# A change to a kernel

A Trainium2 kernel in Tile for eight cores. Each change is traced through the code before it is run; then its result is given, and at the end why.

## The inputs

From the reference program:

~~~python
D_MODEL = 1024
BATCH = 1
SEQ = 512
DEPTH = 1
CHUNK = 64
Q_BLOCK = 128
FOX_HEADS = 6
FOX_HEAD_DIM = 64
FOX_WIDTH = FOX_HEADS * FOX_HEAD_DIM
FOX_FORGET_BIAS_MEAN = 3.0
HGRN_HEADS = 4
HGRN_KEY_DIM = 128
HGRN_VAL_DIM = 96
HGRN_KEY_WIDTH = HGRN_HEADS * HGRN_KEY_DIM
HGRN_VAL_WIDTH = HGRN_HEADS * HGRN_VAL_DIM
CONV_CH = 256
CONV_WIDTH = 31
N_BRANCH = 3
BRANCH_WIDTH = FOX_WIDTH + HGRN_VAL_WIDTH + CONV_CH
D_FF = 2816
FFN_CONV_WIDTH = 3
EPS = 1e-6
IN_SIZES = (FOX_WIDTH, FOX_WIDTH, FOX_WIDTH, FOX_HEADS,
            HGRN_KEY_WIDTH, HGRN_KEY_WIDTH, HGRN_VAL_WIDTH, HGRN_VAL_WIDTH,
            CONV_CH, CONV_CH, N_BRANCH * D_MODEL)
IN_WIDTH = sum(IN_SIZES)
IN_SPLITS = tuple(int(v) for v in np.cumsum(IN_SIZES)[:-1])
kernel_name = "hybrid_fox_hgrn2_conformer_gated_trunk"
_first_inputs = setup_float32
_narrow_inputs = setup_float32
~~~

The reference program's inputs, by name, type and shape, before any split over the cores:

~~~text
x: bfloat16 [1, 512, 1024]
norm_mix_g: bfloat16 [1, 1024]
w_in: bfloat16 [1, 1024, 6534]
fox_forget_b: bfloat16 [1, 6]
fox_q_norm_g: bfloat16 [1, 64]
fox_k_norm_g: bfloat16 [1, 64]
hgrn_lb_logits: bfloat16 [1, 512]
hgrn_out_norm_g: bfloat16 [1, 96]
conv_dw_w: bfloat16 [1, 31, 256]
conv_dw_b: bfloat16 [1, 256]
conv_norm_g: bfloat16 [1, 256]
conv_norm_b: bfloat16 [1, 256]
gate_b: bfloat16 [1, 3072]
w_branch: bfloat16 [1, 1024, 1024]
w_out: bfloat16 [1, 1024, 1024]
norm_ffn_g: bfloat16 [1, 1024]
w_up: bfloat16 [1, 1024, 5632]
ffn_dw_w: bfloat16 [1, 3, 2816]
ffn_dw_b: bfloat16 [1, 2816]
w_down: bfloat16 [1, 2816, 1024]
~~~

## The kernel

This version passes the check below. Parts that the changes do not touch are left out, as marked.

~~~python
from contextlib import ExitStack
import numpy as np
import ml_dtypes
from concourse import mybir, bass
AF = mybir.ActivationFunctionType
ALU = mybir.AluOpType
AX = mybir.AxisListType
BF = mybir.dt.bfloat16
F32 = mybir.dt.float32
G = [list(range(8))]
EPS = 1e-6
PSUM = bass.MemoryType.PSUM
def input_shard_spec():
    return {}
def _consts():
    r = np.arange(128)
    u, t = r[:, None], r[None, :]
    ident = (u == t).astype(np.float32)
    dl, mk = [], []
    for h in (64, 32, 16, 8, 4, 2, 1):
        mid = (t // (2 * h)) * (2 * h) + h
        right = t >= mid
        dl.append(np.where(right, (u >= mid) & (u <= t), (u > t) & (u < mid)))
        mk.append((u // (2 * h) == t // (2 * h)) & (u % (2 * h) < h) & (t % (2 * h) >= h))
    dl.append(u <= t)
    mk.append(u == t)
    suf = u > t
    ones = np.ones((128, 128))
    neg = np.where(t > u, -1e30, 0.0)
    bd = np.tile(np.eye(32), (4, 1))
    a = np.concatenate([ident, suf, ones, neg, bd] + dl, 1).astype(ml_dtypes.bfloat16)
    m = np.concatenate(mk, 1).astype(ml_dtypes.bfloat16)
    f = np.concatenate([(u <= t), ones], 1).astype(np.float32)
    flags = np.zeros((8, 128), np.float32)
    flags[1::2] = 1.0
    return a, m, f, flags
def kernel(tc, ins, outs):
    nc = tc.nc
    out = outs[0]
    pid = nc.partition_id()
# ... lines 41 to 46 stand in the diff
    d_a = nc.inline_tensor(ca_, name="const_a")
    d_m = nc.inline_tensor(cm_, name="const_m")
    d_f = nc.inline_tensor(cf_, name="const_f")
    d_fl = nc.inline_tensor(cfl_, name="const_fl")
    V, S, T, P = nc.vector, nc.scalar, nc.tensor, nc.gpsimd
    def rsq(o, i, eps):
        S.activation(o, i, AF.Ln, bias=eps)
        S.activation(o, o, AF.Exp, scale=-0.5)
    def sig_log(o, x, e):
        S.activation(e, x, AF.Abs)
        S.activation(e, e, AF.Exp, scale=-1.0)
        S.activation(e, e, AF.Ln, bias=1.0)
        V.scalar_tensor_tensor(o, x, 0.0, e, ALU.min, ALU.subtract)
    def tt(o, a, b, op):
        return V.tensor_tensor(o, a, b, op)
    with tc.sbuf_pool(name="main", bufs=1) as sb:
        def tl(shape, dt, name, tag=None, bufs=1):
            return sb.tile(shape, dt, name=name, tag=tag or name, bufs=bufs)
        gsend, grecv = tl([128, 8, 192], BF, "gsend"), tl([128, 8, 192], BF, "grecv")
# ... lines 66 to 71 stand in the diff
        osend = [tl([64, 256], BF, f"osend{i}") for i in range(4)]
        orecv = [tl([64, 8, 256], BF, f"orecv{i}") for i in range(4)]
        SP = nc.sync
        E = mybir.EngineType
        stack = ExitStack()
# ... lines 77 to 83 stand in the diff
        c_id = tl([128, 128], BF, "c_id")
        c_a = tl([128, 3 * 128 + 32 + 1024], BF, "c_a")
# ... lines 86 to 92 stand in the diff
        wcol = tl([128, 8], BF, "wcol")
        cb = tl([32, 1], BF, "cb")
        gb = tl([128, 3], BF, "gb")
        lng, lnb = tl([128, 2], BF, "lng"), tl([128, 2], BF, "lnb")
        gffn = tl([128, 8], BF, "gffn")
        xm = tl([64, 1024], BF, "xm")
        wba, wbb, wbc = tl([128, 3, 1024], BF, "wba"), tl([96, 4, 1024], BF, "wbb"), tl([128, 2, 1024], BF, "wbc")
        wout = tl([128, 8, 1024], BF, "wout")
        wdn = tl([128, 3, 1024], BF, "wdn")
        MT = [(0, 128), (128, 128), (256, 96)]
        fw, fbb = tl([128, 3, 3], BF, "fw"), tl([128, 3], BF, "fbb")
        epst = tl([128, 1], F32, "epst")
        U = tl([128, 552], BF, "U")
        aug = tl([128, 4, 2, 66], BF, "aug")
        gcol = tl([66, 1], F32, "gcol")
        zero = tl([128, 512], BF, "zero")
        id2 = tl([64, 64], BF, "id2")
# ... lines 110 to 131 stand in the diff
        SP.dma_start(out=wbc[:], in_=wb[768:1024, :].rearrange("(k p) c -> p k c", p=128))
        SP.dma_start(out=wba[:], in_=wb[0:384, :].rearrange("(k p) c -> p k c", p=128))
        SP.dma_start(out=wbb[:], in_=wb[384:768, :].rearrange("(k p) c -> p k c", p=96))
        for i in range(2):
            SP.dma_start(out=wout[:, 4 * i:4 * i + 4, :],
                         in_=ins["w_out"][0].rearrange("(k p) c -> p k c", p=128)[:, 4 * i:4 * i + 4, :])
        gmf = tl([128, 8], F32, "gmf")
        V.memset(zero[:], 0.0)
        P.dma_start(out=fb[:], in_=ins["fox_forget_b"][0:1, bass.ds(ha, 1)].to_broadcast([128, 1]))
        P.memset(wcol[96:128, :], 0.0)
        for q in range(4):
            n = 8 if q < 3 else 7
            P.dma_start(out=wcol[32 * q:32 * q + 32, 0:n],
                        in_=ins["conv_dw_w"][0, 8 * q:8 * q + n, bass.ds(pid * 32, 32)].rearrange("m c -> c m"))
# ... lines 146 to 152 stand in the diff
        P.dma_start(out=gho[:], in_=ins["hgrn_out_norm_g"][0:1, :].rearrange("a p -> p a"))
        P.dma_start(out=gb[:], in_=ins["gate_b"][0, bass.ds(pid * 384, 384)].rearrange("(n p) -> p n", p=128))
        P.dma_start(out=lng[:], in_=ins["conv_norm_g"][0].rearrange("(k p) -> p k", p=128))
        P.dma_start(out=lnb[:], in_=ins["conv_norm_b"][0].rearrange("(k p) -> p k", p=128))
        P.dma_start(out=gffn[:], in_=ins["norm_ffn_g"][0].rearrange("(k p) -> p k", p=128))
        ident = c_id[:]
        dsuf = c_a[:, 0:128]
        ones = c_a[:, 128:256]
        negm = c_a[:, 256:384]
        bd = c_a[:, 384:416]
        dlev = c_a[:, 416:1440]
        V.memset(epst[:], EPS)
        V.memset(aug[:, :, 0, 64:66], 1.0)
# ... lines 166 to 173 stand in the diff
                inc = cc.remote_dma_broadcast_einops(dst, src, remote_sem=sems[i], **kw)
# ... lines 175 to 181 stand in the diff
                def sm(dt=F32):
                    return psm.tile([128, 512 if dt == F32 else 1024], dt, tag="sm", name="sm")
                def warm(n, N=512):
# ... lines 185 to 191 stand in the diff
                    if dve:
# ... lines 193 to 223 stand in the diff
                sumsq(1, True)
                sumsq(2)
                rsq(ssq[1][:], ssq[1][:], epst[:])
# ... lines 227 to 277 stand in the diff
                    eng.tensor_tensor(ks[i], Eb[i][:, 0:7, :], kb.unsqueeze(1).to_broadcast([128, 7, 128]), ALU.mult)
                def h_qs(i, eng):
                    qb = qT_h[:, i * 128:(i + 1) * 128]
                    eng.tensor_tensor(qs[i], Eb[i], qb.unsqueeze(1).to_broadcast([128, 8, 128]), ALU.mult)
                def h_score(i):
                    qb = qT_h[:, i * 128:(i + 1) * 128]
                    kb = kT_h[:, i * 128:(i + 1) * 128]
                    pa = big()
                    for l in range(8):
                        if l < 7:
                            T.matmul(pa[:, l * 128:(l + 1) * 128], ks[i][:, l, :], qs[i][:, l, :], start=True, stop=True)
                        else:
                            T.matmul(pa[:, l * 128:(l + 1) * 128], kb, qb, start=True, stop=True)
# ... lines 291 to 368 stand in the diff
                        T.transpose(ptr[0:66, a * 512 + t * 128:a * 512 + (t + 1) * 128], aug[:, t, a, :], ident)
# ... lines 370 to 375 stand in the diff
                    N = (qt + 1) * 128
                    ps = sm()
                    T.matmul(ps[:, 0:N], qT[:, qt * 128:N], kT[:, 0:N], start=True, stop=False)
                    T.matmul(ps[:, qt * 128:N], ident, negm, start=False, stop=True)
                    V.tensor_reduce(nm[qt][:], ps[:, 0:N], AX.X, ALU.max, negate=True)
                    Pr = tl([128, 512], BF, f"Pr{qt}")
                    S.activation(Pr[:, 0:N], ps[:, 0:N], AF.Exp, bias=nm[qt][:], accum_out=rsum[qt][:])
                    return Pr
                def at_t(qt, Pr):
                    N = (qt + 1) * 128
                    pp = sm(BF)
# ... lines 387 to 393 stand in the diff
                    po2 = sm()
                    for j in range(qt + 1):
                        T.matmul(po2[:, 0:64], PT[:, j * 128:(j + 1) * 128], vb[:, j, :], start=j == 0, stop=j == qt)
                    on = sb.tile([128, 64], BF, name="on", tag="on", bufs=2)
                    V.tensor_scalar(on[:], po2[:, 0:64], rsum[qt][:], None, ALU.mult)
                    return on
                def at_f(qt, on):
                    pot = sm(BF)
# ... lines 402 to 453 stand in the diff
                PT1 = at_t(1, Pr1)
# ... lines 455 to 494 stand in the diff
                tt(mu2[:], mu[:], mu[:], ALU.mult)
                var = tl([128, 64], F32, "var")
                V.scalar_tensor_tensor(var[:], pl[:, 64:128], 1.0 / 256.0, mu2[:], ALU.mult, ALU.subtract)
                V.tensor_scalar(var[:], var[:], 0.0, None, ALU.max)
                rsq(var[:], var[:], epst[:])
                yl = tl([128, 2, 64], F32, "yl")
                tt(yl[:], yc[:], mu[:].unsqueeze(1).to_broadcast([128, 2, 64]), ALU.subtract)
                tt(yl[:], yl[:], var[:].unsqueeze(1).to_broadcast([128, 2, 64]), ALU.mult)
                for i in range(2):
                    V.tensor_scalar(yl[:, i, :], yl[:, i, :], lng[:, i:i + 1], lnb[:, i:i + 1], ALU.mult, ALU.add)
                ye = tl([128, 2, 64], F32, "ye")
                yls = tl([128, 2, 64], F32, "yls")
                sig_log(yls[:], yl[:], ye[:])
                S.activation(yls[:], yls[:], AF.Exp)
# ... lines 509 to 514 stand in the diff
                gv = grecv[:].rearrange("p R (i r) -> p (R i) r", r=64)
                for n in (2, 0, 1):
                    S.activation(gt[:, 8 * n:8 * n + 8, :], gv[:, 8 * n:8 * n + 8, :], AF.Tanh, scale=0.5)
                S.preload_act_table_set("natural_log_exp_and_others")
                V.tensor_scalar(id2[:], ident[0:64, 0:64], 2.0, None, ALU.mult)
                ya = tl([128, 3, 64], BF, "ya")
                V.tensor_copy(ya[0:64, :, :], arecv[:, 0:6:2, :])
                V.tensor_copy(ya[64:128, :, :], arecv[:, 1:6:2, :])
                bsel = tl([96, 4, 64], BF, "bsel")
                tt(bsel[:], brecv[:, 0:8:2, :], brecv[:, 1:8:2, :], ALU.add)
                pC, pA, pB = ps8(), ps8(), ps8()
# ... lines 526 to 538 left out
                def gmul(o, n, pp, hs):
                    V.scalar_tensor_tensor(o[:, hs, :], gt[:, 8 * n + hs.start:8 * n + hs.stop, :], 1.0, v8(pp[:])[:, hs, :], ALU.add, ALU.mult)
                gmul(m1, 2, pC, slice(0, 8))
                gmul(m2, 0, pA, slice(0, 8))
                tt(m1[:], m1[:], m2[:], ALU.add)
                for h in range(2):
                    hs = slice(4 * h, 4 * h + 4)
                    gmul(m3, 1, pB, hs)
                    tt(mg[:, hs, :], m1[:, hs, :], m3[:, hs, :], ALU.add)
                pX = [ps8(), ps8()]
# ... lines 549 to 551 left out
                pS = ps8()
                def v4(ap):
                    return ap.rearrange("p (j r) -> p j r", j=4)
                for kh in range(2):
                    for j in range(8):
                        o_ = pX[j // 4][:, (j % 4) * 64:(j % 4 + 1) * 64]
                        if kh == 0:
                            T.matmul(o_, xm[:, j * 128:(j + 1) * 128], id2[:], start=j % 4 == 0, stop=False)
                        for k in range(4 * kh, 4 * kh + 4):
                            T.matmul(o_, wout[:, k, j * 128:(j + 1) * 128], mg[:, k, :], start=False, stop=k == 7 and j % 4 == 3)
                for h in range(2):
                    hs = slice(4 * h, 4 * h + 4)
                    S.activation(sq2[:, hs, :], v4(pX[h][:, 0:256]), AF.Square, scale=1.0 / 64.0)
                    V.scalar_tensor_tensor(x2g[:, hs, :], v4(pX[h][:, 0:256]), 0.5, gffn[:, hs].unsqueeze(2).to_broadcast([128, 4, 64]), ALU.mult, ALU.mult)
                    for j in range(4 * h, 4 * h + 4):
                        T.matmul(pS[:, 0:64], ones, sq2[:, j, :], start=j == 0, stop=j == 7)
                r2 = tl([128, 64], F32, "r2")
                rsq(r2[:], pS[:, 0:64], epst[:])
                S.preload_act_table_set("silu_and_others")
                for h in range(4):
                    tt(hsend[h][:], x2g[:, 2 * h:2 * h + 2, :], r2[:].unsqueeze(1).to_broadcast([128, 2, 64]), ALU.mult)
                    send(hrecv[h][:], hsend[h][:], 4 + h, repeat="R p j r -> S p R j r")
# ... lines 574 to 585 stand in the diff
                    return pd8.tile([128, 512], F32, tag="d", name="d")
                pgt = [ps9() for _ in range(3)]
                pvt = [ps9() for _ in range(3)]
                hid = tl([128, 3, 512], BF, "hid", "wz_h")
                def up(p_, w, m, ks_):
# ... lines 591 to 615 stand in the diff
                        for jj in range(2):
                            j = pc_ * 2 + jj
                            for m in ms:
                                n = MT[m][1]
                                T.matmul(pd[jj][:], wdn[0:n, m, j * 128:(j + 1) * 128], hid[0:n, m, :], start=m == 0, stop=m == 2)
                    for jj in range(2):
                        (V.tensor_copy if jj else S.copy)(dsend[pc_][:, :, jj, :], pd[jj][:].rearrange("p (s r) -> p s r", s=8))
                    send(drecv[pc_][:], dsend[pc_][:], 8 + pc_, rearrange="R p S j r -> S p R j r")
                w9 = ps9()
                for _ in range(3):
                    T.matmul(w9[:], zero[:, 0:128], zero[:], start=True, stop=True)
                for q in range(4):
                    pf = ps9()
                    for jq in range(2):
                        j = q * 2 + jq
                        o_ = pf[0:64, jq * 128:(jq + 1) * 128]
                        T.matmul(o_, x2b[:, j, :], ident, start=True, stop=False)
                        for r in range(8):
                            T.matmul(o_, drecv[q][:, r, jq, :], ident, start=False, stop=r == 7)
                    V.tensor_copy(osend[q][:], pf[0:64, 0:256])
                    send(orecv[q][:], osend[q][:], 12 + q, repeat="R p f -> S p R f")
                    SP.dma_start(out=out[0].rearrange("(R p) f -> p R f", p=64)[:, :, q * 256:(q + 1) * 256], in_=orecv[q][:])
        stack.close()
~~~

## The check

Each version is built for the chip and then run in the instruction-level simulator with its race detector on. The run must end, and the outputs must be finite and agree with the reference within bounds. A version can fail by a data race, a semaphore race, a deadlock, NaN or inf, wrong values, a read of memory that it has not written, or a refusal by the build. The simulator fills memory that was never written with NaN and refuses most reads of bytes that still belong to an earlier tile. Tile gives a tile its slot at its first write; tiles of one tag take their slots in the order in which the code first writes them, while other ready work may be reordered; a deadlock over slots is found when the kernel is built.

## Change 1, to the kernel above

~~~diff
--- before.py
+++ after.py
@@ -41,6 +41,7 @@
     half = pid % 2
     hb = pid // 2
     ha = pid % 6
+    prev = bass.ds(hb * 2, 1)
     x = ins["x"][0]
     w_in = ins["w_in"][0].rearrange("(k p) c -> p k c", p=128)
     ca_, cm_, cf_, cfl_ = _consts()
@@ -66,6 +67,7 @@
         csend, crecv = tl([32, 8, 64], BF, "csend"), tl([32, 8, 64], BF, "crecv")
         asend, arecv = tl([64, 8, 64], BF, "asend"), tl([64, 8, 64], BF, "arecv")
         bsend, brecv = tl([96, 8, 64], BF, "bsend"), tl([96, 8, 64], BF, "brecv")
+        ssend, srecv = tl([128, 96], BF, "ssend"), tl([128, 8, 96], BF, "srecv")
         hsend = [tl([128, 2, 64], BF, f"hsend{i}") for i in range(4)]
         hrecv = [tl([128, 8, 2, 64], BF, f"hrecv{i}") for i in range(4)]
         drecv = [tl([128, 8, 2, 64], BF, f"drecv{i}") for i in range(4)]
@@ -77,7 +79,8 @@
         stack.enter_context(tc.manual_schedule(engines={E.PE, E.Activation, E.DVE, E.SP, E.Pool}))
         xs = [tl([128, 1024], BF, f"xs{t}") for t in range(4)]
         wz_h = tl([128, 8, 224], BF, "wz_h")
-        wz_a = tl([128, 8, 257], BF, "wz_a")
+        wz_a = tl([128, 8, 192], BF, "wz_a")
+        wz_b = tl([128, 8, 65], BF, "wz_b")
         wz_q = tl([128, 8, 128], BF, "wz_q")
         wz_g = tl([128, 8, 96], BF, "wz_g")
         wz_gl = tl([128, 8, 384], BF, "wz_gl")
@@ -86,7 +89,7 @@
         c_m = tl([128, 8, 128], BF, "c_m")
         c_f = tl([128, 256], F32, "c_f")
         flag = tl([128, 1], F32, "flag")
-        gmix = tl([128, 8], BF, "gmix")
+        g8 = tl([8, 128], BF, "g8")
         gq, gk = tl([64, 1], BF, "gq"), tl([64, 1], BF, "gk")
         fb = tl([128, 1], BF, "fb")
         gho = tl([96, 1], BF, "gho")
@@ -110,22 +113,22 @@
         for t in range(4):
             S.dma_start(out=xs[t][:], in_=x[t * 128:(t + 1) * 128, :])
         SP.dma_start(out=c_id[:], in_=d_a[:, 0:128])
-        SP.dma_start(out=gmix[:], in_=ins["norm_mix_g"][0].rearrange("(k p) -> p k", p=128))
+        SP.dma_start(out=g8[:], in_=ins["norm_mix_g"][0].rearrange("(k p) -> k p", p=128))
         S.preload_act_table_set("natural_log_exp_and_others")
         def ldw(dst, off):
             SP.dma_start(out=dst, in_=w_in[:, :, bass.ds(off, dst.shape[2])])
+        for i in range(3):
+            ldw(wz_a[:, :, i * 64:i * 64 + 64], ha * 64 + 384 * i)
         ldw(wz_h[:, :, 0:128], hb * 128 + 1670)
         ldw(wz_h[:, :, 128:224], hb * 96 + 2182)
+        SP.dma_start(out=c_a[:], in_=d_a[:, 128:])
         ldw(wz_q[:], hb * 128 + 1158)
-        for i in range(3):
-            ldw(wz_a[:, :, i * 64:i * 64 + 64], ha * 64 + 384 * i)
-        SP.dma_start(out=c_a[:], in_=d_a[:, 128:])
-        ldw(wz_a[:, :, 192:193], ha + 1152)
-        ldw(wz_a[:, :, 193:225], pid * 32 + 3206)
-        ldw(wz_a[:, :, 225:257], pid * 32 + 2950)
-        ldw(wz_g[:], hb * 96 + 2566)
+        ldw(wz_b[:, :, 0:1], ha + 1152)
+        ldw(wz_b[:, :, 1:33], pid * 32 + 3206)
+        ldw(wz_b[:, :, 33:65], pid * 32 + 2950)
         SP.dma_start(out=c_m[:], in_=d_m[:, :].rearrange("p (l t) -> p l t", l=8))
         SP.dma_start(out=c_f[:], in_=d_f[:, :])
+        ldw(wz_g[:], hb * 96 + 2566)
         ldw(wz_gl[:], pid * 384 + 3462)
         SP.dma_start(out=xm[:], in_=x[bass.ds(pid * 64, 64), :])
         wb = ins["w_branch"][0]
@@ -146,7 +149,6 @@
         P.dma_start(out=cb[:], in_=ins["conv_dw_b"][0:1, bass.ds(pid * 32, 32)].rearrange("a p -> p a"))
         P.dma_start(out=gq[:], in_=ins["fox_q_norm_g"][0:1, :].rearrange("a p -> p a"))
         P.dma_start(out=gk[:], in_=ins["fox_k_norm_g"][0:1, :].rearrange("a p -> p a"))
-        P.tensor_copy(gmf[:], gmix[:])
         P.memset(U[:], 0.0)
         P.memset(bsend[:], 0.0)
         P.dma_start(out=flag[:], in_=d_fl[bass.ds(pid, 1), :].rearrange("a p -> p a"))
@@ -166,8 +168,8 @@
         V.memset(gcol[:], 1.0)
         with tc.collective(
             replica_groups=G,
-            shared_outs=[grecv[:], crecv[:], arecv[:], brecv[:]] + [z[:] for z in hrecv + drecv + orecv],
-            sems=16,
+            shared_outs=[srecv[:], grecv[:], crecv[:], arecv[:], brecv[:]] + [z[:] for z in hrecv + drecv + orecv],
+            sems=17,
         ) as cc:
             sems = list(cc.sems)
             def send(dst, src, i, **kw):
@@ -175,7 +177,6 @@
                 cc.wait_inc(sems[i], inc, acquire=[dst])
             A2A = "R p S f -> S p R f"
             hT = tl([128, 8, 512], BF, "hT")
-            hown = tl([128, 8, 256], BF, "hown")
             with tc.tile_pool(name="psA", bufs=2, space=PSUM) as pbig, tc.tile_pool(name="psB", bufs=4, space=PSUM) as psm:
                 def big(dt=F32):
                     return pbig.tile([128, 1024 if dt == F32 else 2048], dt, tag="big", name="big")
@@ -185,7 +186,12 @@
                     w_ = sm()
                     for _ in range(n):
                         T.matmul(w_[:, 0:N], zero[:, 0:128], zero[:, 0:N], start=True, stop=True)
+                def own(i, n=128):
+                    return bass.ds(half * 256 + i * 128, n)
                 warm(9)
+                pgm = sm(BF)
+                T.transpose(pgm[:, 0:8], g8[:], ident[0:8, 0:8])
+                V.tensor_copy(gmf[:], pgm[:, 0:8])
                 ssq = [tl([128, 1], F32, f"ss{t}") for t in range(4)]
                 def sumsq(t, dve=False):
                     sq = sb.tile([128, 1024], BF, name="sqj", tag="sqj", bufs=2)
@@ -193,31 +199,27 @@
                         V.tensor_tensor_reduce(sq[:], xs[t][:], xs[t][:], 1.0 / 1024.0, 0.0, ALU.mult, ALU.add, ssq[t][:])
                     else:
                         S.activation(sq[:], xs[t][:], AF.Square, scale=1.0 / 32.0, accum_out=ssq[t][:])
-                def xnorm(t):
-                    xn = sb.tile([128, 1024], BF, name="xn", tag="xn", bufs=2)
-                    V.tensor_scalar(xn[:], xs[t][:], ssq[t][:], None, ALU.mult)
+                def xnorm(t, eng):
+                    xn = sb.tile([128, 1024], BF, name="xn", tag="xn", bufs=3)
+                    eng.tensor_scalar(xn[:], xs[t][:], ssq[t][:], None, ALU.mult)
+                    return xn
+                def xtr(xn):
                     pt = sm(BF)
                     for k in range(8):
                         T.transpose(pt[:, k * 128:(k + 1) * 128], xn[:, k * 128:(k + 1) * 128], ident)
                     return pt
                 def evac_t(t, pt, n=8):
                     tt(hT[:, 0:n, t * 128:(t + 1) * 128], pt[:].rearrange("p (k s) -> p k s", k=8)[:, 0:n, :],
-                       gmix[:, 0:n].unsqueeze(2).to_broadcast([128, n, 128]), ALU.mult)
+                       gmf[:, 0:n].unsqueeze(2).to_broadcast([128, n, 128]), ALU.mult)
                     for k in range(n, 8):
                         S.activation(hT[:, k, t * 128:(t + 1) * 128], pt[:, k * 128:(k + 1) * 128], AF.Copy, scale=gmf[:, k:k + 1])
-                def hsrc(i):
-                    return hT[:, :, i * 128:(i + 1) * 128] if i < 2 else hown[:, :, (i - 2) * 128:(i - 1) * 128]
-                zh = big()
-                zh4 = zh[:].rearrange("p (i c) -> p i c", i=4)
-                def zh_mm(i):
-                    l = hsrc(i)
-                    for k in range(8):
-                        T.matmul(zh4[:, i, 0:224], l[:, k, :], wz_h[:, k, :], start=k == 0, stop=k == 7)
-                zs = tl([128, 4, 257], F32, "zs")
+                zs = tl([128, 4, 192], F32, "zs")
+                zbs = tl([128, 4, 65], F32, "zbs")
+                rqk = tl([128, 8], F32, "rqk")
                 def za_mm(t):
                     pz = sm()
                     for k in range(8):
-                        T.matmul(pz[:, 0:257], hT[:, k, t * 128:(t + 1) * 128], wz_a[:, k, :], start=k == 0, stop=k == 7)
+                        T.matmul(pz[:, 0:192], hT[:, k, t * 128:(t + 1) * 128], wz_a[:, k, :], start=k == 0, stop=k == 7)
                     return pz
                 sumsq(0)
                 rsq(ssq[0][:], ssq[0][:], epst[:])
@@ -227,51 +229,45 @@
                 sumsq(3)
                 rsq(ssq[2][:], ssq[2][:], epst[:])
                 rsq(ssq[3][:], ssq[3][:], epst[:])
-                pt0 = xnorm(0)
-                pt1 = xnorm(1)
+                pt0 = xtr(xnorm(0, V))
+                pt1 = xtr(xnorm(1, V))
                 evac_t(0, pt0)
-                pt2 = xnorm(2)
+                pt2 = xtr(xnorm(2, P))
                 evac_t(1, pt1)
-                zh_mm(0)
-                pt3 = xnorm(3)
-                evac_t(2, pt2, 6)
-                zh_mm(1)
+                pt3 = xtr(xnorm(3, P))
+                pz = [za_mm(0)]
+                evac_t(2, pt2, 5)
                 evac_t(3, pt3, 5)
-                V.tensor_copy(hown[:], hT[:, :, bass.ds(half * 256, 256)])
-                pz = [za_mm(0)]
-                zh_mm(2)
-                zh_mm(3)
-                hf = zh4[:, :, 0:128]
-                ex = tl([128, 4, 128], F32, "ex")
+                pz.append(za_mm(1))
+                zh = sm()
+                zh2 = zh[:, 0:448].rearrange("p (i c) -> p i c", i=2)
+                hf = zh2[:, :, 0:128]
+                for c0, c1_ in ((0, 128), (128, 224)):
+                    for i in range(2):
+                        for k in range(8):
+                            T.matmul(zh2[:, i, c0:c1_], hT[:, k, own(i)], wz_h[:, k, c0:c1_], start=k == 0, stop=k == 7)
+                V.tensor_copy(zs[:, 0, :], pz[0][:, 0:192])
+                V.tensor_copy(zs[:, 1, :], pz[1][:, 0:192])
+                ex = tl([128, 2, 128], F32, "ex")
                 S.activation(ex[:], hf, AF.Abs)
                 S.activation(ex[:], ex[:], AF.Exp, scale=-1.0)
                 S.activation(ex[:], ex[:], AF.Ln, bias=1.0)
-                pz.append(za_mm(1))
-                pq = sm()
-                for k in range(8):
-                    T.matmul(pq[:, 0:256], wz_q[:, k, :], hown[:, k, :], start=k == 0, stop=k == 7)
-                V.tensor_copy(zs[:, 0, :], pz[0][:, 0:257])
-                lfb = tl([128, 4, 128], BF, "lfb")
+                lfb = tl([128, 2, 128], BF, "lfb")
                 V.scalar_tensor_tensor(lfb[:], hf, 0.0, ex[:], ALU.min, ALU.subtract)
-                dk = tl([128, 4, 128], F32, "ex2")
+                dk = tl([128, 2, 128], F32, "ex2")
                 V.scalar_tensor_tensor(dk[:], hf, 0.0, ex[:], ALU.max, ALU.add)
-                S.copy(zs[:, 1, :], pz[1][:, 0:257])
-                qT_h = tl([128, 256], BF, "qT_h")
-                S.copy(qT_h[:], pq[:, 0:256])
-                kn = tl([128, 4, 128], BF, "kn")
+                kn = tl([128, 2, 128], BF, "kn")
                 S.activation(kn[:], dk[:], AF.Exp, scale=-1.0)
-                hib = tl([128, 4, 96], BF, "hib")
-                S.copy(hib[:], zh4[:, :, 128:224])
                 HG = [tl([128, 31, 128], BF, f"HG{i}") for i in range(2)]
                 Eb = [z[:, 0:8, :] for z in HG]
                 qs = [z[:, 8:16, :] for z in HG]
                 Am = [z[:, 16:24, :] for z in HG]
                 ks = [z[:, 24:31, :] for z in HG]
-                kT_h = tl([128, 256], BF, "kT_h")
+                kT_h, qT_h = tl([128, 256], BF, "kT_h"), tl([128, 256], BF, "qT_h")
                 def h_exp(i):
                     pe = big()
                     for h in range(2):
-                        T.matmul(pe[:, h * 512:(h + 1) * 512], lfb[:, 2 + i, :], dlev[:, h * 512:(h + 1) * 512], start=True, stop=True)
+                        T.matmul(pe[:, h * 512:(h + 1) * 512], lfb[:, i, :], dlev[:, h * 512:(h + 1) * 512], start=True, stop=True)
                     S.activation(Eb[i], pe[:].rearrange("p (l t) -> p l t", l=8), AF.Exp)
                 def h_ks(i, eng):
                     kb = kT_h[:, i * 128:(i + 1) * 128]
@@ -291,78 +287,108 @@
                     return pa
                 def h_mask(i, pa):
                     tt(Am[i], pa[:].rearrange("p (l t) -> p l t", l=8), c_m[:], ALU.mult)
+                pz.append(za_mm(2))
                 h_exp(0)
+                h_exp(1)
+                psf = sm()
+                for i in range(2):
+                    T.matmul(psf[:, i * 128:(i + 1) * 128], dsuf, lfb[:, i, :], start=True, stop=True)
                 pkt = sm(BF)
                 for i in range(2):
-                    T.transpose(pkt[:, i * 128:(i + 1) * 128], kn[:, 2 + i, :], ident)
+                    T.transpose(pkt[:, i * 128:(i + 1) * 128], kn[:, i, :], ident)
+                V.tensor_copy(zs[:, 2, :], pz[2][:, 0:192])
                 V.tensor_copy(kT_h[:], pkt[:, 0:256])
-                pz.append(za_mm(2))
-                h_exp(1)
+                pq = sm()
+                for k in range(8):
+                    T.matmul(pq[:, 0:256], wz_q[:, k, :], hT[:, k, own(0, 256)], start=k == 0, stop=k == 7)
+                h_ks(0, V)
+                V.tensor_copy(qT_h[:], pq[:, 0:256])
+                h_qs(0, V)
+                es = tl([128, 2, 128], BF, "es")
+                S.activation(es[:], psf[:, 0:256].rearrange("p (i k) -> p i k", i=2), AF.Exp)
+                hib = tl([128, 2, 96], BF, "hib")
+                S.copy(hib[:], zh2[:, :, 128:224])
+                kend = tl([128, 2, 128], BF, "kend")
+                P.tensor_tensor(kend[:], kn[:], es[:], ALU.mult)
                 pz.append(za_mm(3))
-                psf = sm()
-                for i in range(3):
-                    T.matmul(psf[:, i * 128:(i + 1) * 128], dsuf, lfb[:, i, :], start=True, stop=i > 0)
-                    if i == 0:
-                        T.matmul(psf[:, 0:128], ones, lfb[:, 1, :], start=False, stop=True)
-                V.tensor_copy(zs[:, 2, :], pz[2][:, 0:257])
-                h_qs(0, V)
-                h_ks(0, V)
-                S.copy(zs[:, 3, :], pz[3][:, 0:257])
-                es = tl([128, 3, 128], BF, "es")
-                S.activation(es[:], psf[:, 0:384].rearrange("p (i k) -> p i k", i=3), AF.Exp)
-                h_ks(1, P)
+                pzb = sm()
+                for t in range(4):
+                    for k in range(8):
+                        T.matmul(pzb[:, t * 65:(t + 1) * 65], hT[:, k, t * 128:(t + 1) * 128], wz_b[:, k, :], start=k == 0, stop=k == 7)
+                S.copy(zs[:, 3, :], pz[3][:, 0:192])
+                S.copy(zbs[:], pzb[:, 0:260].rearrange("p (t c) -> p t c", t=4))
+                h_ks(1, V)
                 h_qs(1, V)
-                kend = tl([128, 3, 128], BF, "kend")
-                tt(kend[:], kn[:, 0:3, :], es[:], ALU.mult)
                 pa0 = h_score(0)
+                KV = tl([128, 96], F32, "KV")
+                Sb = tl([128, 2, 96], BF, "Sb")
+                pst = sm()
+                for i in range(2):
+                    T.matmul(pst[:, i * 96:(i + 1) * 96], kend[:, i, :], hib[:, i, :], start=True, stop=True)
+                V.tensor_copy(KV[:], pst[:, 0:96])
+                V.scalar_tensor_tensor(ssend[:], KV[:], Eb[1][:, 7, 127:128], pst[:, 96:192], ALU.mult, ALU.add)
+                send(srecv[:], ssend[:], 16, repeat="R p f -> S p R f")
+                V.tensor_scalar(zbs[:, :, 0], zbs[:, :, 0], fb[:], None, ALU.add)
                 h_mask(0, pa0)
-                V.tensor_scalar(zs[:, :, 192], zs[:, :, 192], fb[:], None, ALU.add)
+                pa1 = h_score(1)
                 ls = tl([128, 4, 33], F32, "ls")
                 lse = tl([128, 4, 33], F32, "lse")
-                sig_log(ls[:], zs[:, :, 192:225], lse[:])
+                sig_log(ls[:], zbs[:, :, 0:33], lse[:])
                 sg = tl([128, 4, 32], F32, "sg")
                 S.activation(sg[:], ls[:, :, 1:33], AF.Exp)
-                sqk = tl([128, 4, 128], F32, "sqk", "xn", 2)
-                S.activation(sqk[:], zs[:, :, 0:128], AF.Square, scale=0.125)
+                sqk = tl([128, 4, 128], F32, "sqk", "xn", 3)
+                P.tensor_tensor(sqk[:], zs[:, :, 0:128], zs[:, :, 0:128], ALU.mult)
                 un = tl([128, 4, 32], BF, "un")
-                P.tensor_tensor(un[:], zs[:, :, 225:257], sg[:], ALU.mult)
-                vb = tl([128, 4, 64], BF, "vb")
-                P.tensor_copy(vb[:], zs[:, :, 128:192])
-                wdg = tl([128, 8, 32], BF, "wdg")
-                P.tensor_tensor(wdg[:], wcol[:].unsqueeze(2).to_broadcast([128, 8, 32]), bd.unsqueeze(1).to_broadcast([128, 8, 32]), ALU.mult)
+                P.tensor_tensor(un[:], zbs[:, :, 33:65], sg[:], ALU.mult)
                 lfx = tl([128, 4], F32, "lfx")
                 V.memset(lfx[:, 0:1], 0.0)
                 for t in range(3):
                     tt(lfx[:, 1 + t:2 + t], lfx[:, t:t + 1], ls[:, t, 0:1], ALU.add)
-                rqk = tl([128, 8], F32, "rqk")
                 V.tensor_reduce(rqk[:], sqk[:].rearrange("p t (a d) -> p (t a) d", a=2), AX.X, ALU.add)
+                V.tensor_scalar(rqk[:], rqk[:], 1.0 / 64.0, None, ALU.mult)
                 rsq(rqk[:], rqk[:], epst[:])
-                pa1 = h_score(1)
                 h_mask(1, pa1)
-                S0 = tl([128, 96], F32, "S0")
-                Sb = tl([128, 2, 96], BF, "Sb")
-                pst = sm()
-                for i in range(2):
-                    T.matmul(pst[:, 0:96], kend[:, i, :], hib[:, i, :], start=i == 0, stop=i == 1)
-                T.matmul(pst[:, 128:224], kend[:, 2, :], hib[:, 2, :], start=True, stop=True)
-                V.tensor_scalar(S0[:], pst[:, 0:96], flag[:], None, ALU.mult)
-                P.tensor_copy(Sb[:, 0, :], S0[:])
-                V.scalar_tensor_tensor(Sb[:, 1, :], S0[:], Eb[0][:, 7, 127:128], pst[:, 128:224], ALU.mult, ALU.add)
+                phg = sm()
+                for k in range(8):
+                    T.matmul(phg[0:96, 0:256], wz_g[:, k, :], hT[:, k, own(0, 256)], start=k == 0, stop=k == 7)
+                hge = tl([96, 256], F32, "hge")
+                hgl = tl([96, 256], F32, "hgl")
+                S.activation(hge[:], phg[0:96, 0:256], AF.Abs)
+                S.activation(hge[:], hge[:], AF.Exp, scale=-1.0)
+                S.activation(hge[:], hge[:], AF.Ln, bias=1.0)
+                wdg = tl([128, 8, 32], BF, "wdg")
+                vb = tl([128, 4, 64], BF, "vb")
                 for t in range(4):
-                    tt(aug[:, t, :, 0:64], zs[:, t, 0:128].rearrange("p (a d) -> p a d", a=2),
-                       rqk[:, 2 * t:2 * t + 2].unsqueeze(2).to_broadcast([128, 2, 64]), ALU.mult)
+                    P.tensor_tensor(aug[:, t, :, 0:64], zs[:, t, 0:128].rearrange("p (a d) -> p a d", a=2),
+                                    rqk[:, 2 * t:2 * t + 2].unsqueeze(2).to_broadcast([128, 2, 64]), ALU.mult)
+                P.tensor_tensor(wdg[:], wcol[:].unsqueeze(2).to_broadcast([128, 8, 32]), bd.unsqueeze(1).to_broadcast([128, 8, 32]), ALU.mult)
+                pu = sm(BF)
+                for t in range(4):
+                    T.transpose(pu[0:32, t * 128:(t + 1) * 128], un[:, t, :], ident)
+                V.tensor_copy(U[0:32, 32:544], pu[0:32, 0:512])
+                for q in range(1, 4):
+                    P.tensor_copy(U[32 * q:32 * q + 32, 32 - 8 * q:544 - 8 * q], U[0:32, 32:544])
+                P.tensor_copy(vb[:], zs[:, :, 128:192])
+                V.tensor_scalar(Sb[:, 0, :], srecv[:, prev, :].rearrange("p a f -> p (a f)"), flag[:], None, ALU.mult)
+                V.scalar_tensor_tensor(Sb[:, 1, :], Sb[:, 0, :], Eb[0][:, 7, 127:128], KV[:], ALU.mult, ALU.add)
+                V.scalar_tensor_tensor(hgl[:], phg[0:96, 0:256], 0.0, hge[:], ALU.min, ALU.subtract)
+                hgs = tl([96, 256], F32, "hgs")
+                V.tensor_scalar(hgs[:], phg[0:96, 0:256], gho[:], None, ALU.mult)
                 pc = sm()
                 T.matmul(pc[:, 0:4], c_f[:, 0:128], ls[:, :, 0], start=True, stop=False)
                 T.matmul(pc[:, 0:4], c_f[:, 128:256], lfx[:, 0:4], start=False, stop=True)
                 V.tensor_scalar(aug[:, :, 1, 64], pc[:, 0:4], -1.0, None, ALU.mult)
                 V.scalar_tensor_tensor(aug[:, :, 1, 65], pc[:, 0:4], -1.0, aug[:, :, 1, 64], ALU.mult, ALU.subtract)
                 V.scalar_tensor_tensor(gcol[0:64, :], gq[:], 0.125, gk[:], ALU.mult, ALU.mult)
-                pu = sm(BF)
-                for t in range(4):
-                    T.transpose(pu[0:32, t * 128:(t + 1) * 128], un[:, t, :], ident)
-                V.tensor_copy(U[0:32, 32:544], pu[0:32, 0:512])
-                for q in range(1, 4):
-                    P.tensor_copy(U[32 * q:32 * q + 32, 32 - 8 * q:544 - 8 * q], U[0:32, 32:544])
+                po = sm()
+                for i in range(2):
+                    o_ = po[0:96, i * 128:(i + 1) * 128]
+                    for l in range(8):
+                        T.matmul(o_, hib[:, i, :], Am[i][:, l, :], start=l == 0, stop=False)
+                    T.matmul(o_, Sb[:, i, :], qs[i][:, 7, :], start=False, stop=True)
+                sqo = tl([96, 256], BF, "sqo")
+                S.activation(sqo[:], po[0:96, 0:256], AF.Square, scale=float(96 ** -0.5))
+                tt(hgs[:], po[0:96, 0:256], hgs[:], ALU.mult)
                 ptr = sm(BF)
                 for t in range(4):
                     for a in range(2):
@@ -370,6 +396,12 @@
                 qT, kT = tl([66, 512], BF, "qT"), tl([66, 512], BF, "kT")
                 V.tensor_scalar(qT[:], ptr[0:66, 0:512], gcol[:], None, ALU.mult)
                 S.copy(kT[:], ptr[0:66, 512:1024])
+                pms = sm()
+                T.matmul(pms[0:96, 0:256], ones[0:96, 0:96], sqo[:], start=True, stop=True)
+                rs = tl([96, 256], F32, "rs")
+                S.activation(rs[:], pms[0:96, 0:256], AF.Ln, bias=epst[0:96, :])
+                V.scalar_tensor_tensor(rs[:], rs[:], -0.5, hgl[:], ALU.mult, ALU.add)
+                S.activation(rs[:], rs[:], AF.Exp)
                 nm = [tl([128, 1], F32, f"nm{q}") for q in range(4)]
                 rsum = [tl([128, 1], F32, f"rsum{q}") for q in range(4)]
                 def at_s(qt):
@@ -387,7 +419,7 @@
                     for j in range(qt + 1):
                         T.transpose(pp[:, j * 128:(j + 1) * 128], Pr[:, j * 128:(j + 1) * 128], ident)
                     PT = sb.tile([128, 512], BF, name="PT", tag="PT", bufs=2)
-                    V.tensor_copy(PT[:, 0:N], pp[:, 0:N])
+                    S.copy(PT[:, 0:N], pp[:, 0:N])
                     V.reciprocal(rsum[qt][:], rsum[qt][:])
                     return PT
                 def at_o(qt, PT):
@@ -402,52 +434,29 @@
                     T.transpose(pot[0:64, 0:128], on[:], ident)
                     V.tensor_copy(asend[:, 2 * qt:2 * qt + 2, :], pot[0:64, 0:128].rearrange("p (s r) -> p s r", s=2))
                 def gate(n):
-                    pg = sm()
+                    pg = big()
                     for k in range(8):
-                        T.matmul(pg[:], wz_gl[:, k, n * 128:(n + 1) * 128], hT[:, k, :], start=k == 0, stop=k == 7)
+                        T.matmul(pg[:, 0:512], wz_gl[:, k, n * 128:(n + 1) * 128], hT[:, k, :], start=k == 0, stop=k == 7)
                     return pg
                 def gate_f(n, pg):
-                    S.activation(gsend[:, :, n * 64:(n + 1) * 64], pg[:].rearrange("p (s r) -> p s r", s=8), AF.Identity, bias=gb[:, n:n + 1])
-                phg = sm()
-                for k in range(8):
-                    T.matmul(phg[0:96, 0:256], wz_g[:, k, :], hown[:, k, :], start=k == 0, stop=k == 7)
-                hge = tl([96, 256], F32, "hge")
-                hgl = tl([96, 256], F32, "hgl")
-                sig_log(hgl[:], phg[0:96, 0:256], hge[:])
-                hgs = tl([96, 256], F32, "hgs")
-                V.tensor_scalar(hgs[:], phg[0:96, 0:256], gho[:], None, ALU.mult)
-                po = sm()
-                for i in range(2):
-                    o_ = po[0:96, i * 128:(i + 1) * 128]
-                    T.matmul(o_, Sb[:, i, :], qs[i][:, 7, :], start=True, stop=False)
-                    for l in range(8):
-                        T.matmul(o_, hib[:, 2 + i, :], Am[i][:, l, :], start=False, stop=l == 7)
-                sqo = tl([96, 256], BF, "sqo")
-                S.activation(sqo[:], po[0:96, 0:256], AF.Square, scale=float(96 ** -0.5))
-                tt(hgs[:], po[0:96, 0:256], hgs[:], ALU.mult)
-                Pr3 = at_s(3)
-                pms = sm()
-                T.matmul(pms[0:96, 0:256], ones[0:96, 0:96], sqo[:], start=True, stop=True)
-                rs = tl([96, 256], F32, "rs")
-                S.activation(rs[:], pms[0:96, 0:256], AF.Ln, bias=epst[0:96, :])
-                V.scalar_tensor_tensor(rs[:], rs[:], -0.5, hgl[:], ALU.mult, ALU.add)
-                S.activation(rs[:], rs[:], AF.Exp)
-                tt(bsend[:, bass.ds(half * 4, 4), :], hgs[:].rearrange("p (s r) -> p s r", s=4),
-                   rs[:].rearrange("p (s r) -> p s r", s=4), ALU.mult)
-                send(brecv[:], bsend[:], 3, rearrange=A2A)
+                    S.activation(gsend[:, :, n * 64:(n + 1) * 64], pg[:, 0:512].rearrange("p (s r) -> p s r", s=8), AF.Identity, bias=gb[:, n:n + 1])
                 pcv = sm()
                 for m in range(8):
                     T.matmul(pcv[0:32, :], wdg[:, m, :], U[:, 2 + m:514 + m], start=m == 0, stop=m == 7)
                 S.activation(csend[:], pcv[0:32, :].rearrange("p (s r) -> p s r", s=8), AF.Identity, bias=cb[:])
+                tt(bsend[:, bass.ds(half * 4, 4), :], hgs[:].rearrange("p (s r) -> p s r", s=4),
+                   rs[:].rearrange("p (s r) -> p s r", s=4), ALU.mult)
+                send(brecv[:], bsend[:], 3, rearrange=A2A)
                 send(crecv[:], csend[:], 0, rearrange=A2A)
+                Pr3 = at_s(3)
+                Pr2 = at_s(2)
                 pg0 = gate(0)
-                Pr2 = at_s(2)
                 PT3 = at_t(3, Pr3)
-                gate_f(0, pg0)
                 Pr1 = at_s(1)
                 on3 = at_o(3, PT3)
                 PT2 = at_t(2, Pr2)
                 Pr0 = at_s(0)
+                gate_f(0, pg0)
                 pg1 = gate(1)
                 at_f(3, on3)
                 on2 = at_o(2, PT2)
@@ -455,40 +464,24 @@
                 at_f(2, on2)
                 on1 = at_o(1, PT1)
                 PT0 = at_t(0, Pr0)
-                gate_f(1, pg1)
                 at_f(1, on1)
                 on0 = at_o(0, PT0)
                 at_f(0, on0)
                 send(arecv[:], asend[:], 1, rearrange=A2A)
-                pg2 = gate(2)
-                gate_f(2, pg2)
-                send(grecv[:], gsend[:], 2, rearrange=A2A)
-            wup = ins["w_up"][0].rearrange("(k p) c -> p k c", p=128)
-            wug, wuv = tl([128, 8, 352], BF, "wug", "HG0"), tl([128, 8, 352], BF, "wuv", "HG1")
-            SP.dma_start(out=wug[:], in_=wup[:, :, bass.ds(pid * 352, 352)])
-            for m, (o, n) in enumerate(MT):
-                SP.dma_start(out=fw[0:n, m, :], in_=ins["ffn_dw_w"][0, :, bass.ds(pid * 352 + o, n)].rearrange("t c -> c t"))
-                SP.dma_start(out=fbb[0:n, m:m + 1], in_=ins["ffn_dw_b"][0:1, bass.ds(pid * 352 + o, n)].rearrange("a c -> c a"))
-            SP.dma_start(out=wuv[:], in_=wup[:, :, bass.ds(pid * 352 + 2816, 352)])
-            SP.dma_start(out=wdn[:, 0:2, :], in_=ins["w_down"][0, bass.ds(pid * 352, 256), :].rearrange("(k p) c -> p k c", p=128))
-            SP.dma_start(out=wdn[0:96, 2, :], in_=ins["w_down"][0, bass.ds(pid * 352 + 256, 96), :])
-            with tc.tile_pool(name="psC", bufs=8, space=PSUM) as pc8:
-                def ps8(dt=F32):
-                    return pc8.tile([128, 512 if dt == F32 else 1024], dt, tag="c", name="c")
-                def warm8(n, N=512):
-                    w_ = ps8()
-                    for _ in range(n):
-                        T.matmul(w_[:, 0:N], zero[:, 0:128], zero[:, 0:N], start=True, stop=True)
+                gate_f(1, pg1)
                 yc = tl([128, 2, 64], BF, "yc")
                 for q in range(4):
                     V.tensor_copy(yc[32 * q:32 * q + 32, :, :], crecv[:, q:8:4, :])
                 ycq = tl([128, 2, 64], BF, "ycq")
                 tt(ycq[:], yc[:], yc[:], ALU.mult)
-                pl = ps8()
+                pg2 = gate(2)
+                pl = sm()
                 for i in range(2):
                     T.matmul(pl[:, 0:64], ones, yc[:, i, :], start=i == 0, stop=i == 1)
                 for i in range(2):
                     T.matmul(pl[:, 64:128], ones, ycq[:, i, :], start=i == 0, stop=i == 1)
+                gate_f(2, pg2)
+                send(grecv[:], gsend[:], 2, rearrange=A2A)
                 mu = tl([128, 64], F32, "mu")
                 V.tensor_scalar(mu[:], pl[:, 0:64], 1.0 / 256.0, None, ALU.mult)
                 mu2 = tl([128, 64], F32, "mu2")
@@ -509,6 +502,23 @@
                 ycs = tl([128, 2, 64], BF, "ycs")
                 tt(ycs[:], yl[:], yls[:], ALU.mult)
                 S.preload_act_table_set("silu_and_others")
+                warm(6)
+            wup = ins["w_up"][0].rearrange("(k p) c -> p k c", p=128)
+            wug, wuv = tl([128, 8, 352], BF, "wug", "HG0"), tl([128, 8, 352], BF, "wuv", "HG1")
+            SP.dma_start(out=wug[:], in_=wup[:, :, bass.ds(pid * 352, 352)])
+            for m, (o, n) in enumerate(MT):
+                SP.dma_start(out=fw[0:n, m, :], in_=ins["ffn_dw_w"][0, :, bass.ds(pid * 352 + o, n)].rearrange("t c -> c t"))
+                SP.dma_start(out=fbb[0:n, m:m + 1], in_=ins["ffn_dw_b"][0:1, bass.ds(pid * 352 + o, n)].rearrange("a c -> c a"))
+            SP.dma_start(out=wuv[:], in_=wup[:, :, bass.ds(pid * 352 + 2816, 352)])
+            SP.dma_start(out=wdn[:, 0:2, :], in_=ins["w_down"][0, bass.ds(pid * 352, 256), :].rearrange("(k p) c -> p k c", p=128))
+            SP.dma_start(out=wdn[0:96, 2, :], in_=ins["w_down"][0, bass.ds(pid * 352 + 256, 96), :])
+            with tc.tile_pool(name="psC", bufs=8, space=PSUM) as pc8:
+                def ps8(dt=F32):
+                    return pc8.tile([128, 512 if dt == F32 else 1024], dt, tag="c", name="c")
+                def warm8(n, N=512):
+                    w_ = ps8()
+                    for _ in range(n):
+                        T.matmul(w_[:, 0:N], zero[:, 0:128], zero[:, 0:N], start=True, stop=True)
                 def v8(ap):
                     return ap.rearrange("p (j r) -> p j r", j=8)
                 gt = tl([128, 24, 64], BF, "gt", "zs")
@@ -574,12 +584,8 @@
                 for h in range(2):
                     S.activation(x2b[:, 4 * h:4 * h + 4, :], v4(pX[h][:, 0:256]), AF.Copy, scale=0.5)
                 warm8(9)
-            wdiag = tl([128, 3, 3, 128], BF, "wdiag", "ex2")
-            gsb = tl([128, 3, 514], BF, "gsb", "wz_a")
-            P.memset(gsb[:, :, 0:2], 0.0)
-            for m, (o, n) in enumerate(MT):
-                P.tensor_tensor(wdiag[0:n, m, :, :], fw[0:n, m, :].unsqueeze(2).to_broadcast([n, 3, 128]),
-                                c_id[0:n, :].unsqueeze(1).to_broadcast([n, 3, 128]), ALU.mult)
+            fwf = tl([128, 3, 3], F32, "fwf")
+            P.tensor_copy(fwf[:], fw[:])
             dsend = [tl([128, 8, 2, 64], BF, f"dsend{i}", f"xs{i}") for i in range(4)]
             with tc.tile_pool(name="psD", bufs=8, space=PSUM) as pd8:
                 def ps9():
@@ -591,25 +597,22 @@
                     o, n = MT[m]
                     for k in ks_:
                         T.matmul(p_[0:n, :], w[:, k, o:o + n], hrecv[k // 2][:, :, k % 2, :], start=k == 0, stop=k == 7)
-                def conv(m):
-                    o, n = MT[m]
-                    pv = ps9()
-                    for i in range(3):
-                        T.matmul(pv[0:n, :], wdiag[0:n, m, i, 0:n], gsb[0:n, m, i:i + 512], start=i == 0, stop=i == 2)
-                    s1 = sb.tile([128, 512], BF, name="s1", tag="s1", bufs=3)
-                    S.activation(s1[0:n, :], pv[0:n, :], AF.Silu, bias=fbb[0:n, m:m + 1])
-                    return s1
                 for p_ in range(4):
                     for m in range(3):
                         up(pgt[m], wug, m, (2 * p_, 2 * p_ + 1))
+                c1s = []
                 for m, (o, n) in enumerate(MT):
-                    (S.copy if m % 2 else V.tensor_copy)(gsb[0:n, m, 2:514], pgt[m][0:n, :])
-                s1s = []
+                    up(pvt[m], wuv, m, range(0, 8))
+                    c1 = tl([128, 512], F32, f"c1{m}", "sqj", 2)
+                    S.activation(c1[0:n, :], pgt[m][0:n, :], AF.Identity, scale=fwf[0:n, m, 2:3], bias=fbb[0:n, m:m + 1])
+                    c1s.append(c1)
                 for m, (o, n) in enumerate(MT):
-                    up(pvt[m], wuv, m, range(0, 4))
-                    s1s.append(conv(m))
-                    up(pvt[m], wuv, m, range(4, 8))
-                    tt(hid[0:n, m, :], pvt[m][0:n, :], s1s[m][0:n, :], ALU.mult)
+                    c1, g_ = c1s[m], pgt[m]
+                    V.scalar_tensor_tensor(c1[0:n, 1:], g_[0:n, 0:511], fw[0:n, m, 1:2], c1[0:n, 1:], ALU.mult, ALU.add)
+                    V.scalar_tensor_tensor(c1[0:n, 2:], g_[0:n, 0:510], fw[0:n, m, 0:1], c1[0:n, 2:], ALU.mult, ALU.add)
+                    s1 = sb.tile([128, 512], BF, name="s1", tag="s1", bufs=3)
+                    S.activation(s1[0:n, :], c1[0:n, :], AF.Silu)
+                    tt(hid[0:n, m, :], pvt[m][0:n, :], s1[0:n, :], ALU.mult)
                 for pc_ in range(4):
                     pd = [ps9(), ps9()]
                     for ms in ((0, 1), (2,)):
~~~

### Trace

1. Hunks in order.
   - `prev = bass.ds(hb * 2, 1)`: a register index.
   - `ssend`/`srecv`: new send and receive buffers.
   - `wz_a` is cut to 192 columns, with a new `wz_b` of 65.
   - `g8 [8,128]` replaces `gmix`; the weight loads are reordered.
   - `P.tensor_copy(gmf, gmix)` is removed.
   - `shared_outs` gains `srecv`, and `sems` goes from 16 to 17.
   - `hown` is removed in favour of `own()`; `gmf` now comes from a transpose.
   - `xn` gets bufs=3, two of its tiles on Pool; `zh` moves from `big` to `sm`.
   - HGRN runs on two chunks instead of four, with the state exchanged on semaphore 16.
   - The fox and gate phase is reordered, `gate` uses `big`, and the conv norm moves into psA/psB.
   - FFN: `wdiag`, `gsb` and `conv` go. `fwf` and three `c1` tiles on tag `sqj` come.

2. gmf. Does anyone write it before the evacuation? `T.transpose(pgm[:, 0:8], g8[:], ident[0:8, 0:8])` takes 8 partitions by 128 columns to 128 by 8, bf16 in and out, even count, unit step. `V.tensor_copy(gmf[:], pgm[:, 0:8])` writes all of gmf, and `evac_t` reads it afterwards. The removed Pool copy is replaced by this one.

3. PSUM `sm`, 4 slots, one bank each. First writes: warm, pgm, pt0, pt1, pt2 (fifth, after warm), pt3 (after pgm), pz0 (after pt0, freed by `evac_t(0, pt0)`), pz1 (after pt1), zh (after pt2, freed by evac 2), pz2 (after pt3), psf, pkt, pq. The long holder is zh, until `S.copy(hib[:], ...)`. Could pq wait on zh while hib waits on pq? The ACT work from zh to hib is the activations on `ex` and into `kn`, the two h_exp evacuations and es. These need zh, `pe` and psf, all issued on PE ahead of pq, so no cycle forms. Later, phg is last read by `hgs`, printed before pc, and po by `tt(hgs...)` before ptr.

4. `big`, 2 slots: pe0, pe1, pa0, pa1, then pg0, pg1, pg2. `h_mask(0, pa0)` precedes the first write of pa1. `gate_f(0, pg0)` stands before `gate(1)`, and `gate_f(1, pg1)` before `gate(2)`. pg0 and pg1 need pa0 and pa1, whose masks are earlier. This closes.

5. Accumulation bits. zh2 holds 448 fp32 = 1792 bytes, inside one bank. Its four groups run one after another, each complete before the next start=True, and as the Trainium skill on PSUM says a start clears bits and not data, so finished sums survive. `po` now opens with `start=l == 0` and ends with the Sb matmul `stop=True`; i=0 is finished before i=1 starts. pzb and pst are sequential too.

6. State values. `ssend = KV * Eb[1][:,7,127] + pst[:,96:192]` is chunk 0's state decayed through chunk 1, plus chunk 1's own. An odd core takes slot `hb*2`, its even partner; an even core multiplies by flag 0. `Sb[:,1] = Sb[:,0]*Eb[0][...] + KV` gives the state at the second chunk. The semaphore is `sems[16]` of 17, and the others use 0 to 15. `send` ends with `cc.wait_inc(..., acquire=[dst])` before the reads. Values agree.

7. Pool operands: `xnorm(2, P)` reads xs and ssq, `kend` reads kn and es, `sqk` and `aug` read zs and rqk. All are SBUF, so the no-PSUM rule holds. `sqk` lost its 0.125 scale, and `rqk * 1/64` restores it.

8. Tag `xn`, 3 slots: xn0, xn1, xn2, then xn3 reuses xn0's slot, which `xtr` of xn0 has read earlier in the code. sqk follows as the fifth. No wait on later work.

9. FFN reads of `fw`. The loads are `fw[0:n, m, :]` with n = 128, 128, 96. `P.tensor_copy(fwf[:], fw[:])` reads all 128 partitions of all three m. Who writes `fw[96:128, 2, :]`? No printed line does, and the earlier code read only `fw[0:n, m, :]`. So the copy takes 32 partitions x 3 elements that no printed line wrote. The later use, `fwf[0:n, m, 2:3]`, leaves those out, so the values go no further, but the read itself is of unwritten memory. The left-out lines 526 to 538 and 549 to 551 cannot be checked for a memset.

10. Tag `sqj`. `c1 = tl([128, 512], F32, f"c1{m}", "sqj", 2)` shares two slots with the sumsq scratch, 2048 bytes each, the size of [128,1024] bf16. The four sumsq tiles are long finished. In the first m loop the ACT instruction `S.activation(c1[0:n, :], pgt[m][0:n, :], AF.Identity, ...)` is the first write:
    - m=0: c10 takes one slot.
    - m=1: c11 takes the other.
    - m=2: c12 is a third tile while bufs is 2, and must wait for c10 or c11 to be released.

11. When is c10 released? Its readers are in the second loop: two `V.scalar_tensor_tensor(c1..., c1...)` on DVE, then `S.activation(s1[0:n, :], c1[0:n, :], AF.Silu)` on ACT. The list `c1s` keeps all three live across the loop boundary. Thus the ACT order as written is Identity c10, Identity c11, Identity c12, Silu c10, Silu c11, Silu c12.

12. Could ACT take Silu c10 ahead of Identity c12? The code is under `tc.manual_schedule(engines={E.PE, E.Activation, E.DVE, E.SP, E.Pool})`, entered before these lines and left by `stack.close()` at the end, so Activation is among the engines whose written order is kept. ACT itself is strict FIFO by the Trainium skill's TensorE page. Identity c12 waits for the release of c10. That release waits for Silu c10, which stands behind Identity c12 on the same queue. Silu c11 stands behind it as well, so the second slot gives no way out. This is a cycle, and it does not depend on timing.

13. The remaining FFN parts. psD has 8 slots with pgt and pvt in six of them; `s1` has bufs=3 for three tiles. The taps `g_[0:511]` with fw 1 and `g_[0:510]` with fw 2-back match a causal width-3 convolution. Slot sharing elsewhere: `gt` on `zs` is 3072 against 3072 bytes, and `hid` on `wz_h` is 3072 against 3584. Nothing else stands out.

14. Weighing. Two faults were found. The unwritten part of `fw` is met only if the program runs. The three live c1 tiles on two slots close a wait on the ACT order for every schedule that keeps that order, and a slot deadlock is found while the kernel is built, before any simulation. The slot deadlock is expected first; if the builder were to let Silu c10 pass ahead, the partial `fw` read would come next. The forecast is a deadlock at the first write of c12.

Verdict before the run: it deadlocks (chance of passing: 4 in 100).

### Result

The version deadlocked.

~~~text
concourse.bass_interp.DeadlockException: Deadlock detected!
Tile c12_1100 (needed by I-1101, InstActivation from kernel.py::607) is waiting for a slot of tag 'sqj' of pool 'main' (bufs=2); all of that tag's slots are held by c10_1080, c11_1090.
If the tiles on a line above must be live at the same time, raise bufs= for their tag or give some of them another tag.
Core 0, ins I-1105, InstActivation from kernel.py::614 deadlocked waiting for instruction I-1101, InstActivation from kernel.py::607 to start in instruction I-1105
Core 0, ins I-1106, InstTensorTensor from kernel.py::62 deadlocked waiting for instruction I-1105, InstActivation from kernel.py::614 to complete in instruction I-1106
Core 0, ins I-1107, InstTensorScalarPtr from kernel.py::611 deadlocked waiting for instruction I-1106, InstTensorTensor from kernel.py::62 to start in instruction I-1107
Core 0, ins I-1108, InstTensorScalarPtr from kernel.py::612 deadlocked waiting for instruction I-1107, InstTensorScalarPtr from kernel.py::611 to complete in instruction I-1108
Core 0, ins I-1110, InstActivation from kernel.py::614 deadlocked waiting for instruction I-1107, InstTensorScalarPtr from kernel.py::611 to complete in instruction I-1110
Core 0, ins I-1110, InstActivation from kernel.py::614 deadlocked waiting for instruction I-1108, InstTensorScalarPtr from kernel.py::612 to complete in instruction I-1110
Core 0, ins I-1110, InstActivation from kernel.py::614 deadlocked waiting for instruction I-1105, InstActivation from kernel.py::614 to start in instruction I-1110
Core 0, ins I-1111, InstTensorTensor from kernel.py::62 deadlocked waiting for instruction I-1110, InstActivation from kernel.py::614 to complete in instruction I-1111
Core 0, ins I-1111, InstTensorTensor from kernel.py::62 deadlocked waiting for instruction I-1108, InstTensorScalarPtr from kernel.py::612 to start in instruction I-1111
Core 0, ins I-1112, InstTensorScalarPtr from concourse/ker
~~~

## Trying a fix

Steps 10 to 12 found it: c12_1100, first written by I-1101 at line 607, lacks a slot of `sqj`; c10_1080 and c11_1090 hold both. I-1105 at line 614 is the Silu queued behind it. Tag `xn` already has three idle 2048-byte slots. Step 9's partial `fw` read is mended too.

~~~diff
--- before.py
+++ after.py
@@ -586,5 +586,6 @@
                 warm8(9)
             fwf = tl([128, 3, 3], F32, "fwf")
-            P.tensor_copy(fwf[:], fw[:])
+            for m, (o, n) in enumerate(MT):
+                P.tensor_copy(fwf[0:n, m, :], fw[0:n, m, :])
             dsend = [tl([128, 8, 2, 64], BF, f"dsend{i}", f"xs{i}") for i in range(4)]
             with tc.tile_pool(name="psD", bufs=8, space=PSUM) as pd8:
@@ -604,5 +605,5 @@
                 for m, (o, n) in enumerate(MT):
                     up(pvt[m], wuv, m, range(0, 8))
-                    c1 = tl([128, 512], F32, f"c1{m}", "sqj", 2)
+                    c1 = tl([128, 512], F32, f"c1{m}", "xn", 3)
                     S.activation(c1[0:n, :], pgt[m][0:n, :], AF.Identity, scale=fwf[0:n, m, 2:3], bias=fbb[0:n, m:m + 1])
                     c1s.append(c1)
~~~

Three `c1` tiles now meet three slots of `xn`, whose last users, the `xn` tiles and `sqk`, are read out long before the FFN. Sizes match at 2048 bytes, so the space total stays. The `fwf` copies read only loaded rows, and later uses stay within `0:n`. The remaining risk is a race or wrong value in the reordered HGRN exchange or gate phase, which the deadlock would have hidden; the traced values agree, so passing is likely. Chance of passing: 85 in 100.

The patched version passed the check.

The run confirms the patch as a whole, in the simulator and not on a chip. It cures the fault: the three `c1` tiles stay live together, as the change set out, and no part of the change is given up. The `fwf` copy was mended in the same try, so no run shows that the whole-tile copy would have failed, nor that its mend was needed. That the `xn` tiles and `sqk` are the last users of tag `xn` before the FFN is read from the printed lines alone; lines 526 to 538 and 549 to 551 are left out.

## Why change 1 failed

The deciding rule is that a slot is freed only after its tile's last use, while `tc.manual_schedule(...)`, which names `E.Activation`, holds the written order. Before the change the gate went to `gsb` and the convolution to PSUM, so in the printed lines `sqj` served only the sumsq scratch, which is not carried from one call to the next in a list. `s1` had three slots for its three tiles.

On a chip. The build stops while the instructions are being ordered, so no program exists and nothing reaches a chip.

The trace in hindsight. Steps 10 to 12 decided it. Step 12 inferred from `manual_schedule` that ACT keeps its written order, and the message bears that out.

Step 9's second finding, the copy of `fw[96:128, 2, :]`, was not reached in the failing run. The patched version does not have it, because it copies only `fw[0:n, m, :]`. That nothing writes those bytes rests partly on the left-out lines 526 to 538 and 549 to 551.

To carry over. When a change splits one loop in two and carries tiles between them in a list, count the tiles live at the boundary against the tag's bufs, and check whether the reader that frees a slot stands behind the waiting write on an engine with fixed order.
